# A change to a kernel

A Trainium2 kernel in Tile for eight cores. Each change is traced through the code before it is run; then its result is given, and at the end why.

## The inputs

From the reference program:

~~~python
D_MODEL = 2048
BATCH = 1
SEQ = 512
DEPTH = 1
CHUNK = 64
ATT_HEADS = 16
ATT_KV_HEADS = 4
ATT_GROUP = ATT_HEADS // ATT_KV_HEADS
ATT_HEAD_DIM = 64
ATT_Q_WIDTH = ATT_HEADS * ATT_HEAD_DIM
ATT_KV_WIDTH = ATT_KV_HEADS * ATT_HEAD_DIM
WINDOW = 128
WINDOW_CHUNKS = WINDOW // CHUNK
HG_HEADS = 8
HG_KEY_DIM = 128
HG_VAL_DIM = 128
HG_K_WIDTH = HG_HEADS * HG_KEY_DIM
HG_V_WIDTH = HG_HEADS * HG_VAL_DIM
D_FF = 5504
CONV_WIDTH = 3
N_MOD = 6
EPS = 1e-6
IN_SPLIT_SIZES = (ATT_Q_WIDTH, ATT_KV_WIDTH, ATT_KV_WIDTH, HG_K_WIDTH, HG_K_WIDTH, HG_V_WIDTH, HG_V_WIDTH, D_MODEL, D_MODEL)
IN_WIDTH = ATT_Q_WIDTH + 2 * ATT_KV_WIDTH + 2 * HG_K_WIDTH + 2 * HG_V_WIDTH + 2 * D_MODEL
kernel_name = 'hybrid_swa_sink_hgrn2_convffn_block'
_drawn_inputs = setup_float32
def setup_float32(seed: int = 0) -> dict:
    key = jax.random.key(0)
    ks = jax.random.split(key, 20)
    f32 = jnp.float32
    def dense(k, shape, fan_in):
        return jax.random.normal(k, shape, f32) * fan_in ** -0.5
    def gain(k, shape):
        return 1.0 + 0.02 * jax.random.normal(k, shape, f32)
    return {
        'x': jax.random.normal(ks[0], (BATCH, SEQ, D_MODEL), f32),
        'c': jax.random.normal(ks[1], (BATCH, D_MODEL), f32),
        'w_mod': dense(ks[2], (DEPTH, D_MODEL, N_MOD * D_MODEL), D_MODEL),
        'b_mod': 0.02 * jax.random.normal(ks[3], (DEPTH, N_MOD * D_MODEL), f32),
        'pre_mix_norm': gain(ks[4], (DEPTH, D_MODEL)),
        'w_in': dense(ks[5], (DEPTH, D_MODEL, IN_WIDTH), D_MODEL),
        'attn_sinks': jax.random.normal(ks[6], (DEPTH, ATT_HEADS), f32),
        'hg_lower_bounds': 0.1 * jax.random.normal(ks[7], (DEPTH + 1, HG_K_WIDTH), f32),
        'hg_out_norm': gain(ks[8], (DEPTH, HG_V_WIDTH)),
        'w_branch_a': dense(ks[9], (DEPTH, ATT_Q_WIDTH, D_MODEL), ATT_Q_WIDTH),
        'w_branch_b': dense(ks[10], (DEPTH, HG_V_WIDTH, D_MODEL), HG_V_WIDTH),
        'w_out': dense(ks[11], (DEPTH, D_MODEL, D_MODEL), D_MODEL),
        'post_mix_norm': gain(ks[12], (DEPTH, D_MODEL)),
        'pre_ffn_norm': gain(ks[13], (DEPTH, D_MODEL)),
        'w_ffn_up': dense(ks[14], (DEPTH, D_MODEL, 2 * D_FF), D_MODEL),
        'ffn_conv_w': dense(ks[15], (DEPTH, CONV_WIDTH, D_FF), CONV_WIDTH),
        'ffn_conv_b': 0.02 * jax.random.normal(ks[16], (DEPTH, D_FF), f32),
        'w_ffn_down': dense(ks[17], (DEPTH, D_FF, D_MODEL), D_FF),
        'post_ffn_norm': gain(ks[18], (DEPTH, D_MODEL)),
    }
def setup_float32(seed=0):
    import zlib
    import numpy as np
    out = dict(_drawn_inputs(seed))
    spreads = {}
    factors = {'pre_mix_norm': 4.715,
     'hg_lower_bounds': 8.0,
     'hg_out_norm': 6.868,
     'post_mix_norm': 5.176,
     'pre_ffn_norm': 13.019,
     'ffn_conv_b': 44.198,
     'post_ffn_norm': 71.17}
    for name, (base, spread) in spreads.items():
        noise = np.random.default_rng([zlib.crc32(name.encode()), seed]).standard_normal(out[name].shape)
        drawn = base * np.exp(spread * noise) if base else spread * noise
        out[name] = jnp.asarray(drawn.astype(out[name].dtype))
    for name, factor in factors.items():
        out[name] = (out[name] * factor).astype(out[name].dtype)
    return out
def setup_inputs():
    return {k: jnp.asarray(v).astype(jnp.bfloat16) for k, v in setup_float32(0).items()}
~~~

## The kernel

This version passes the check below. Parts that the changes do not touch are left out, as marked.

~~~python
import contextlib
import numpy as np
import concourse.bass as bass
from concourse import mybir
BF = mybir.dt.bfloat16
F32 = mybir.dt.float32
U16 = mybir.dt.uint16
I32 = mybir.dt.int32
A = mybir.AluOpType
AF = mybir.ActivationFunctionType
AX = mybir.AxisListType
G8 = [list(range(8))]
C8 = ("core_a", "core_b", "hbm")
EPS = 1e-6
D = 2048
T = 512
def input_shard_spec():
    return {
        "x": (None, None, C8),
        "pre_mix_norm": (None, C8),
        "post_mix_norm": (None, C8),
        "pre_ffn_norm": (None, C8),
# ... lines 23 to 33 left out
LEVELS = (64, 32, 16, 8, 4, 2, 1)
def constant_table():
    p = np.arange(128)[:, None]
    f = np.arange(128)[None, :]
    ident = (p == f)
    dist = np.abs(64 + (p % 64) - f)
    scan = np.tile(f != 0, (128, 4))
    masks = [ident] + [((p // (2 * h)) == (f // (2 * h))) & (p % (2 * h) < h) & (f % (2 * h) >= h) for h in LEVELS]
    return np.concatenate([m.astype(np.float32) for m in [ident, dist, scan, *masks]], axis=1)
def slope_table():
    head = 2 * np.arange(8)[None, :] + np.arange(128)[:, None] // 64
    return np.exp2(-8.0 * (head + 1) / 16).astype(np.float32)
def kernel(tc, ins, outs):
    nc = tc.nc
    import ml_dtypes
    V, S, P, PE, SY = nc.vector, nc.scalar, nc.gpsimd, nc.tensor, nc.sync
    out = outs[0][0]
    table = nc.inline_tensor(constant_table().astype(ml_dtypes.bfloat16), name="ctab")
    slopes = nc.inline_tensor(slope_table(), name="slopetab")
    pid = SY.partition_id()
    gpid = P.partition_id()
    with tc.sbuf_pool(name="sb", bufs=1) as sb, tc.psum_pool(name="ps", bufs=1) as ps, contextlib.ExitStack() as stack:
        pools = [sb]
        def t(shape, dt, name, tag=None, bufs=None, pool=None):
            kw = {}
            if tag:
                kw["tag"] = tag
            if bufs:
                kw["bufs"] = bufs
            return (pool or pools[-1]).tile(shape, dt, name=name, **kw)
        def phase(name):
            if len(pools) > 1:
                pools.pop()
                stack.close()
            pools.append(stack.enter_context(tc.sbuf_pool(name=name, bufs=1, reuse_waits="tile")))
        def acc(name, shape=(128, 512), dt=F32):
            return ps.tile(list(shape), dt, name=name, tag="acc", bufs=3)
        def mm(name, shape=(128, 512), dt=F32):
            return ps.tile(list(shape), dt, name=name, tag="mm", bufs=3)
        def tr(name, shape, dt=BF):
            return ps.tile(list(shape), dt, name=name, tag="tr", bufs=2)
        loads = []
        def follow(later, earlier, sync):
            kind = mybir.DependencyClass.Sync if sync else mybir.DependencyClass.NoSync
            tc.add_manual_dep(later.ins, earlier.ins.name, mybir.DependencyInfo(kind, mybir.DependencyReason.DATA), reason="order by hand")
        def load(dst, src, after=None, parts=1):
            n = dst.shape[1] // parts
            for i in range(parts):
                d = SY.dma_start(out=dst[:, i * n : i * n + n], in_=src[:, i * n : i * n + n])
                for one in loads[-2:-1] + [after] * (after is not None):
                    follow(d, one, True)
                loads.append(d)
        def table_set(name, after):
            p = S.preload_act_table_set(name)
            if after is not None:
                follow(p, after, False)
            return p
        first_set = table_set("natural_log_exp_and_others", None)
        xs = t([128, 4, 256], BF, "xs")
        SY.dma_start(out=xs[:], in_=ins["x"][0].rearrange("(a p) d -> p a d", p=128))
        ct = t([128, 128 + 128 + 512 + 8 * 128], BF, "ct")
        c16 = t([16, 128], BF, "c16")
        S.dma_start(out=c16[:], in_=ins["c"][0].rearrange("(k p) -> k p", p=128))
        S.dma_start(out=ct[:, 0:128], in_=table[:, 0:128])
        rows = t([10, 256], BF, "rows")
        P.dma_start(out=rows[0:6, :], in_=ins["b_mod"][0].rearrange("(m n) -> m n", m=6)[:, bass.ds(gpid * 256, 256)])
        for i, n in enumerate(["pre_mix_norm", "post_mix_norm", "pre_ffn_norm", "post_ffn_norm"]):
            P.dma_start(out=rows[6 + i : 7 + i, :], in_=ins[n][0:1, :])
# ... lines 102 to 107 left out
        def rsqrt(dst, src, scale):
            S.activation(out=dst, in_=src, func=AF.Ln, scale=scale, bias=epst[:])
            return S.activation(out=dst, in_=dst, func=AF.Exp, scale=-0.5)
        wmod = ins["w_mod"][0].rearrange("(h k p) (m n) -> p h k m n", p=128, m=6, h=2)
        wms = {}
        def load_mod(m, after=None):
            for h in range(2):
                w = t([128, 8, 256], BF, "wm%d_%d" % (m, h), tag="wm", bufs=4, pool=sb)
                load(w[:], wmod[:, h, :, m, bass.ds(pid * 256, 256)], after)
                wms[m, h] = w
        load_mod(1)
        load_mod(0)
        win = ins["w_in"][0].rearrange("(k p) n -> p k n", p=128)
        wis = {}
        def load_in(name, cols, after=None):
            w = t([128, 16, sum(n for n, _ in cols)], BF, "w_" + name, tag="w_" + name, pool=sb)
            o = 0
            for n, col in cols:
                load(w[:, :, o : o + n], win[:, :, bass.ds(col, n)], after, 2 if n > 64 else 1)
                o += n
            wis[name] = w
        load_in("ga", [(256, pid * 256 + 5632)])
        hT = [t([128, 8, T], BF, "hT%d" % j, tag="D%d" % j) for j in range(2)]
        oaG = t([128, 8, T], BF, "oaG", tag="E0")
        obG = t([128, 2, 8, 256], BF, "obG", tag="E1")
        mgG = [t([128, 2, 8, 256], BF, "mgG%d" % i) for i in range(2)]
        sxg = t([128, 8, 4], F32, "sxg")
        sg = [t([128, 8, 6], F32, "sg%d" % i) for i in range(2)]
        sc_all = t([128, 2, 4, 128], F32, "sc", tag="x1")
        gts = [t([128, T], BF, "gt%d" % i) for i in range(4)]
        mod1 = t([128, 2, 2], F32, "mod1")
        mod2 = t([128, 4, 2], F32, "mod2")
        uv = t([128, 2, 2], F32, "uv")
        a2 = t([128, 2], F32, "a2")
        eg = t([128, T], F32, "eg", tag="ub")
        cv = t([128, 6, 4], F32, "cv")
        ssx = t([128, 4], F32, "ssx")
        rx = t([128, 4], F32, "rx")
        wba = t([128, 8, 256], BF, "wba", tag="wba")
        wbb = t([128, 8, 256], BF, "wbb", tag="wbb")
        wo = t([128, 16, 256], BF, "wo", tag="wo")
        wus = [t([128, 16, 2, 256], BF, "wu%d" % i) for i in range(2)]
        pa = t([128, 8, 128], BF, "pa", tag="actT")
        fg = [t([128, 8], F32, "fg%d" % a) for a in range(4)]
        one = contextlib.ExitStack()
        opened_now = [None]
        def ready_after(trigger):
            for sig in opened_now[0].barrier_signals:
                kind = mybir.DependencyInfo(mybir.DependencyClass.NoSync, mybir.DependencyReason.DATA)
                tc.add_manual_dep(sig, trigger.ins.name, kind, reason="order by hand")
        def opened(outs_, sems, stream=None):
            cc = one.enter_context(tc.collective(replica_groups=G8, shared_outs=outs_, sems=sems, stream=stream))
            free = list(cc.sems)
            opened_now[0] = cc
            def exchange(dst, src, pat, **kw):
                sem = free.pop(0)
                inc = cc.remote_dma_broadcast_einops(dst, src, remote_sem=sem, repeat=pat, **kw)
                cc.wait_inc(sem, inc, acquire=[dst])
                return cc.last_trigger
            return exchange
        exchange = opened([sxg[:]], 36)
        ssp = t([128, 4], F32, "ssp")
        jx = t([128, 256], BF, "jx", tag="xj")
        for a in range(4):
            V.scalar_tensor_tensor(out=jx[:], in0=xs[:, a, :], scalar=1.0, in1=xs[:, a, :], op0=A.mult, op1=A.mult, accum_out=ssp[:, a : a + 1])
        exchange(sxg[:], ssp[:], "R p f -> S p R f")
        one.close()
        exchange = opened([hT[0][:], hT[1][:], oaG[:], obG[:], mgG[0][:]], 7)
        ce = t([16, 128], F32, "ce")
        S.activation(out=ce[:], in_=c16[:], func=AF.Exp, scale=-1.0)
        V.tensor_scalar(out=ce[:], in0=ce[:], scalar1=1.0, scalar2=None, op0=A.add)
        V.reciprocal(out=ce[:], in_=ce[:])
        cs = t([16, 128], BF, "cs")
        V.tensor_tensor(out=cs[:], in0=ce[:], in1=c16[:], op=A.mult)
        pc = tr("pc", [128, 16])
        PE.transpose(pc[:], cs[:], ident[0:16, 0:16])
        cT = t([128, 16], BF, "cT")
        V.tensor_copy(out=cT[:], in_=pc[:])
        pv = tr("pv", [128, 2, 10])
        for j in range(2):
            PE.transpose(pv[:, j, :], rows[:, 128 * j : 128 * j + 128], ident[0:10, 0:10])
        vec = t([128, 2, 10], F32, "vec")
        V.tensor_copy(out=vec[:], in_=pv[:])
        def modulation(m, dst, after=None):
            pm = tr("pm", (128, 2, 2), F32)
            for h in range(2):
                for j in range(2):
                    for k in range(8):
                        one_ = PE.matmul(pm[:, h, j : j + 1], wms[m, h][:, k, 128 * j : 128 * j + 128], cT[:, 8 * h + k : 8 * h + k + 1], start=k == 0, stop=k == 7)
                        if after is not None:
                            follow(one_, after, False)
            V.tensor_tensor(out=dst, in0=pm[:, 0, :], in1=vec[:, :, m], op=A.add)
            V.tensor_tensor(out=dst, in0=dst, in1=pm[:, 1, :], op=A.add)
        V.tensor_reduce(out=ssx[:], in_=sxg[:].rearrange("p r f -> p f r"), axis=AX.X, op=A.add)
        rsqrt(rx[:], ssx[:], 1.0 / D)
        px = [mm("px%d" % j) for j in range(2)]
        for a in range(4):
            dg = t([128, 128], BF, "dg", bufs=2)
            V.tensor_scalar(out=dg[:], in0=ident, scalar1=rx[:, a : a + 1], scalar2=None, op0=A.mult)
            for j in range(2):
                PE.matmul(px[j][:, a * 128 : a * 128 + 128], xs[:, a, 128 * j : 128 * j + 128], dg[:], start=True, stop=True)
        modulation(1, mod1[:, 1, :])
        modulation(0, mod1[:, 0, :])
        V.scalar_tensor_tensor(out=mod1[:, 1, :], in0=mod1[:, 1, :], scalar=1.0, in1=vec[:, :, 6], op0=A.add, op1=A.mult)
        hown = [t([128, T], BF, "hown%d" % j, tag="ho%d" % j) for j in range(2)]
        S.activation(out=hown[0][:], in_=px[0][:], func=AF.Identity, scale=mod1[:, 1, 0:1], bias=mod1[:, 0, 0:1])
        hready = V.tensor_scalar(out=hown[1][:], in0=px[1][:], scalar1=mod1[:, 1, 1:2], scalar2=mod1[:, 0, 1:2], op0=A.mult, op1=A.add)
        for j in range(2):
            exchange(hT[j][:], hown[j][:], "R p f -> S p R f")
        load_in("f", [(128, pid * 128 + 1536)], hready)
        load_in("q", [(128, pid * 128 + 2560)])
        load_in("kv", [(64, (pid >> 1) * 64 + 1024), (64, (pid >> 1) * 64 + 1280)])
        load_in("a", [(128, pid * 128)])
        load_in("i", [(128, pid * 128 + 3584)])
        load_in("g", [(128, pid * 128 + 4608)])
        load_in("gb", [(256, pid * 256 + 7680)])
        load_mod(2)
        load(wba[:], ins["w_branch_a"][0].rearrange("(k p) n -> p k n", p=128))
        load(wbb[:], ins["w_branch_b"][0].rearrange("(k p) n -> p k n", p=128))
        load_mod(4)
        load(wo[:], ins["w_out"][0].rearrange("(k p) n -> p k n", p=128), parts=2)
        wup = ins["w_ffn_up"][0].rearrange("(k p) (c n) -> p k c n", p=128, c=2)
        def load_up(i, c, after=None):
            n = 256 if i < 2 else 176
            load(wus[i][:, :, c, :], wup[:, :, c, bass.ds(pid * 688 + 256 * i, n)], after, 2)
        load_up(0, 0)
        proj_start = []
        def project(name, o, lo=0, n=T):
            a = acc("z" + name)
            for j in range(2):
                for r in range(8):
                    ins_ = PE.matmul(a[:, 0:n], wis[name][:, 2 * r + j, o : o + 128], hT[j][:, r, lo : lo + n], start=j + r == 0, stop=j + r == 8)
                    proj_start.append(ins_)
            return a[:, 0:n]
        def exp_neg(dst, z, after=None):
            S.activation(out=dst, in_=z, func=AF.Exp, scale=-1.0)
            clamp = V.tensor_scalar(out=dst, in0=dst, scalar1=2.0**60, scalar2=None, op0=A.min)
            if after is not None:
                follow(clamp, after, False)
        def gate(i, lo, n, after=None):
            z = project("ga" if i < 2 else "gb", 128 * (i % 2), lo, n)
            ge = t([128, T], F32, "ge", tag="ge", pool=sb)
            exp_neg(ge[:, 0:n], z, after)
            S.activation(out=ge[:, 0:n], in_=ge[:, 0:n], func=AF.Ln, bias=1.0)
            return S.activation(out=gts[i][:, lo : lo + n], in_=ge[:, 0:n], func=AF.Exp, scale=-1.0)
        gate(0, 0, T)
        def later(**kw):
            follow(P.dma_start(**kw), proj_start[0], True)
        hgr = t([3, 128], BF, "hgr")
        sinkb = t([128, 1], BF, "sinkb")
# ... lines 258 to 262 left out
        slope = t([128, 1], F32, "slope")
        later(out=slope[:], in_=slopes[:, bass.ds(gpid, 1)])
        later(out=ct[:, 128:1792], in_=table[:, 128:1792])
        later(out=cvr[0:3, :], in_=ins["ffn_conv_w"][0])
# ... lines 267 to 274 left out
        plb = tr("plb", [128, 3])
        PE.transpose(plb[:], hgr[:], ident[0:3, 0:3])
        lbv = t([128, 3], F32, "lbv", pool=sb)
        V.tensor_copy(out=lbv[:], in_=plb[:])
        ld = t([128, 1], F32, "ld")
        V.tensor_tensor(out=ld[:], in0=lbv[:, 1:2], in1=lbv[:, 0:1], op=A.subtract)
        lb2 = t([128, 2], F32, "lb2")
        S.activation(out=lb2[:, 0:1], in_=ld[:], func=AF.Exp)
        S.activation(out=lb2[:, 1:2], in_=ld[:], func=AF.Exp, scale=-1.0)
        V.tensor_scalar(out=lb2[:], in0=lb2[:], scalar1=1.0, scalar2=None, op0=A.add)
        V.reciprocal(out=lb2[:], in_=lb2[:])
# ... lines 286 to 288 left out
        S.activation(out=l1[:], in_=e1[:], func=AF.Ln, bias=1.0)
        lf = t([128, T], F32, "lf", tag="df", bufs=2)
        S.activation(out=lf[:], in_=e1[:], func=AF.Ln, scale=lb2[:, 0:1], bias=1.0)
        V.tensor_tensor(out=lf[:], in0=lf[:], in1=l1[:], op=A.subtract)
        bc = t([128, T], F32, "bc")
        V.tensor_tensor_scan(out=bc[:], data0=scanm, data1=lf[:], initial=0.0, op0=A.mult, op1=A.add)
        S.activation(out=l1[:], in_=l1[:], func=AF.Exp, scale=-1.0)
        kT = t([128, T], BF, "kT")
        V.tensor_tensor(out=kT[:], in0=e1[:], in1=l1[:], op=A.mult)
# ... lines 298 to 300 left out
        S.activation(out=eq[:], in_=eq[:], func=AF.Ln, bias=1.0)
        S.activation(out=eq[:], in_=eq[:], func=AF.Exp, scale=-1.0)
        qT = t([128, T], BF, "qT")
        V.scalar_tensor_tensor(out=qT[:], in0=eq[:], scalar=lb2[:, 1:2], in1=zq, op0=A.mult, op1=A.mult)
        def level(i, kk, qq):
            s = mm("lev", (128, 4, 128))
            for a in range(4):
                PE.matmul(s[:, a, :], kk[:, a * 128 : a * 128 + 128], qq[:, a * 128 : a * 128 + 128], start=True, stop=True)
            m = masks[i].bitcast(U16)
            if i == 0:
                V.copy_predicated(out=pt[:], mask=m.unsqueeze(1).to_broadcast([128, 4, 128]), data=s[:])
            else:
                h = LEVELS[i - 1]
                half = lambda v: v.rearrange("p a (n h) -> p a n h", h=2 * h)[:, :, :, h : 2 * h]
# ... lines 315 to 317 left out
        def decay_level(i):
# ... lines 319 to 321 left out
            df = t([128, n, 2 * h], F32, "df", tag="df", bufs=2)
            (P if i >= 2 else V).tensor_tensor(out=df[:], in0=bv, in1=bv[:, :, h - 1 : h].to_broadcast([128, n, 2 * h]), op=A.subtract)
            ee = t([128, n, 2 * h], BF, "ee", tag="ee", bufs=2)
            S.activation(out=ee[:, :, h : 2 * h], in_=df[:, :, h : 2 * h], func=AF.Exp)
# ... lines 326 to 334 left out
        level(0, kT, qT)
        k2 = t([128, T], BF, "k2", tag="ho0", pool=sb)
        S.activation(out=k2[0:64, :], in_=zkv[0:64, :], func=AF.Copy)
        S.activation(out=k2[64:128, :], in_=zkv[0:64, :], func=AF.Copy)
        vT = t([128, T], BF, "vT", tag="vT")
        S.activation(out=vT[64:128, :], in_=zkv[64:128, :], func=AF.Copy)
# ... lines 341 to 343 left out
        S.activation(out=qa[:], in_=zqa, func=AF.Copy)
# ... lines 345 to 347 left out
        V.tensor_scalar(out=bias[:], in0=dist, scalar1=slope[:], scalar2=-1.0, op0=A.mult, op1=A.mult)
        sink = t([128, 1], F32, "sink")
        V.tensor_copy(out=sink[:], in_=sinkb[:])
# ... lines 351 to 356 left out
        S.activation(out=va[0:64, 0, :], in_=pvt[0:64, 0, :], func=AF.Copy)
        S.activation(out=va[:, 1:8, :], in_=pvt[:, 1:8, :], func=AF.Copy)
        mx = t([128, 8], F32, "mx")
        scs = []
        for hf in range(2):
# ... lines 362 to 369 left out
            if hf == 0:
                V.memset(sc[:, 0, 64:128], -1e30)
                V.scalar_tensor_tensor(out=sc[:, 0, 0:64], in0=s[:, 0, 0:64], scalar=0.125, in1=bias[:, 64:128], op0=A.mult, op1=A.add)
                V.scalar_tensor_tensor(out=sc[:, 1:4, :], in0=s[:, 1:4, :], scalar=0.125, in1=bias[:].unsqueeze(1).to_broadcast([128, 3, 128]), op0=A.mult, op1=A.add)
            else:
                V.scalar_tensor_tensor(out=sc, in0=s[:], scalar=0.125, in1=bias[:].unsqueeze(1).to_broadcast([128, 4, 128]), op0=A.mult, op1=A.add)
            V.tensor_reduce(out=mx[:, 4 * hf : 4 * hf + 4], in_=sc, axis=AX.X, op=A.max)
            scs.append(sc)
        decay_level(3)
        nm = t([128, 8], F32, "nm")
        V.tensor_scalar(out=nm[:], in0=mx[:], scalar1=sink[:], scalar2=-1.0, op0=A.max, op1=A.mult)
# ... lines 381 to 384 left out
        S.activation(out=es[:], in_=nm[:], func=AF.Exp, bias=sink[:])
        zv = acc("zv", (128, 4, 128))
        for a in range(4):
            for j in range(2):
                for r in range(8):
                    PE.matmul(zv[:, a, :], hT[j][:, r, a * 128 : a * 128 + 128], wis["i"][:, 2 * r + j, :], start=j + r == 0, stop=j + r == 8)
        modulation(2, mod2[:, 0, :])
        V.tensor_tensor(out=uv[:, 0, :], in0=mod2[:, 0, :], in1=vec[:, :, 7], op=A.mult)
        vt = t([128, 4, 128], BF, "vt")
        S.activation(out=vt[:], in_=zv[:], func=AF.Copy)
        decay_level(4)
        V.tensor_tensor(out=den[:], in0=den[:], in1=es[:], op=A.add)
        V.reciprocal(out=den[:], in_=den[:])
        V.tensor_tensor(out=pa[:, 0:5, :], in0=pa[:, 0:5, :], in1=den[:, 0:5].unsqueeze(2).to_broadcast([128, 5, 128]), op=A.mult)
        P.tensor_tensor(out=pa[:, 5:8, :], in0=pa[:, 5:8, :], in1=den[:, 5:8].unsqueeze(2).to_broadcast([128, 3, 128]), op=A.mult)
        pp = tr("pp", [128, 8, 128])
        for c in range(8):
            PE.transpose(pp[:, c, :], pa[:, c, :], ident)
        paT = t([128, 8, 128], BF, "paT")
        V.tensor_copy(out=paT[:], in_=pp[:])
        poa = mm("poa")
        for c in range(8):
            w = 64 if c == 0 else 128
            for h in range(2):
                PE.matmul(poa[64 * h : 64 * h + 64, 64 * c : 64 * c + 64], va[0:w, c, :], paT[0:w, c, 64 * h : 64 * h + 64], start=True, stop=True)
        oa = t([128, T], BF, "oa", tag="vT")
        S.activation(out=oa[:], in_=poa[:], func=AF.Copy)
        exchange(oaG[:], oa[:], "R p f -> S p R f")
        zg = project("g", 0)
        modulation(4, mod2[:, 2, :])
        V.scalar_tensor_tensor(out=a2[:], in0=mod2[:, 2, :], scalar=1.0, in1=vec[:, :, 8], op0=A.add, op1=A.mult)
# ... lines 416 to 418 left out
        V.tensor_tensor(out=dl[:], in0=b3, in1=b3[:, :, 127:128].to_broadcast([128, 4, 128]), op=A.subtract)
        ek = t([128, 4, 128], BF, "ek", tag="ee", bufs=2)
        S.activation(out=ek[:], in_=dl[:], func=AF.Exp, scale=-1.0)
        kh = t([128, 4, 128], BF, "kh", tag="kq", bufs=2)
        V.tensor_tensor(out=kh[:], in0=kT[:].rearrange("p (a s) -> p a s", a=4), in1=ek[:], op=A.mult)
        dec = t([128, 4], F32, "dec")
        S.activation(out=dec[:], in_=b3[:, :, 127], func=AF.Exp)
        pk = tr("pk", [128, 3, 128])
        for a in range(3):
            PE.transpose(pk[:, a, :], kh[:, a, :], ident)
        kh2 = t([128, 3, 128], BF, "kh2")
        V.tensor_copy(out=kh2[:], in_=pk[:])
        pg = mm("pg", (128, 3, 128))
        for a in range(3):
            PE.matmul(pg[:, a, :], kh2[:, a, :], vt[:, a, :], start=True, stop=True)
        eb = t([128, T], BF, "eb", tag="ee", bufs=2)
        S.activation(out=eb[:], in_=bc[:], func=AF.Exp)
        qh = t([128, T], BF, "qh")
        V.tensor_tensor(out=qh[:], in0=qT[:], in1=eb[:], op=A.mult)
        st = t([128, 3, 128], F32, "st", tag="f0")
        stb = t([128, 3, 128], BF, "stb")
        V.tensor_copy(out=st[:, 0, :], in_=pg[:, 0, :])
        for a in (1, 2):
            V.scalar_tensor_tensor(out=st[:, a, :], in0=st[:, a - 1, :], scalar=dec[:, a : a + 1], in1=pg[:, a, :], op0=A.mult, op1=A.add)
        V.tensor_copy(out=stb[:], in_=st[:])
        decay_level(6)
        exp_neg(eg[:], zg)
        S.activation(out=eg[:], in_=eg[:], func=AF.Ln, bias=1.0)
        zgs = t([128, T], BF, "zgs", tag="ho0", pool=sb)
        V.tensor_scalar(out=zgs[:], in0=zg, scalar1=lbv[:, 2:3], scalar2=None, op0=A.mult)
        po = mm("po", (128, 4, 128))
        for a in range(4):
            PE.matmul(po[:, a, :], vt[:, a, :], pt[:, a, :], start=True, stop=a == 0)
            if a:
                PE.matmul(po[:, a, :], stb[:, a - 1, :], qh[:, a * 128 : a * 128 + 128], start=False, stop=True)
        osq = t([128, T], BF, "osq", tag="kq", bufs=2)
        pof = po[:].rearrange("p a s -> p (a s)")
        S.activation(out=osq[:], in_=pof, func=AF.Square)
        pn = mm("pn")
        PE.matmul(pn[:], ones[:], osq[:], start=True, stop=True)
        rn = t([128, T], F32, "rn", tag="f1")
        S.activation(out=rn[:], in_=pn[:], func=AF.Ln, bias=epst[:])
        V.scalar_tensor_tensor(out=rn[:], in0=rn[:], scalar=0.5, in1=eg[:], op0=A.mult, op1=A.add)
        S.activation(out=rn[:], in_=rn[:], func=AF.Exp, scale=-1.0)
        og = t([128, T], F32, "og", tag="f0")
        V.tensor_tensor(out=og[:], in0=zgs[:], in1=pof, op=A.mult)
        ob = t([128, T], BF, "ob", tag="qa")
        for hf in range(2):
            cols = slice(hf * 256, hf * 256 + 256)
            V.tensor_tensor(out=ob[:, cols], in0=og[:, cols], in1=rn[:, cols], op=A.mult)
            exchange(obG[:, hf], ob[:, cols], "R p f -> S p R f")
        gate(2, 0, 256)
        gate(3, 0, 256)
        mga = t([128, 2, T], BF, "mga", tag="wm", bufs=4, pool=sb)
        for j in range(2):
            ya = acc("ya")
            for k in range(8):
                PE.matmul(ya[:], wba[:, k, 128 * j : 128 * j + 128], oaG[:, k, :], start=k == 0, stop=k == 7)
            V.tensor_tensor(out=mga[:, j, :], in0=ya[:], in1=gts[j][:], op=A.mult)
        phase("late")
        x1 = t([128, 4, 256], F32, "x1", tag="x1", pool=sb)
        ub = t([128, 2, 256], F32, "ub", tag="ub", pool=sb)
        wus.append(t([128, 16, 2, 176], BF, "wu2"))
        identf = t([128, 128], F32, "identf", pool=sb)
        V.tensor_copy(out=identf[:], in_=ident)
        last_yb = [None]
        last_mg = [None]
        last_send = [None]
        def branch(hf, after):
            cols = slice(hf * 256, hf * 256 + 256)
            mg = t([128, 2, 256], BF, "mg", bufs=2)
            for j in range(2):
                yb = acc("yb", (128, 256))
                for k in range(8):
                    last_yb[0] = PE.matmul(yb[:], wbb[:, k, 128 * j : 128 * j + 128], obG[:, hf, k, :], start=k == 0, stop=k == 7)
                    follow(last_yb[0], after, False)
                m1 = t([128, 258], F32, "m1", tag="apad", bufs=2)
                V.tensor_tensor(out=m1[:, 0:256], in0=yb[:], in1=gts[2 + j][:, cols], op=A.mult)
                last_mg[0] = V.tensor_tensor(out=mg[:, j, :], in0=m1[:, 0:256], in1=mga[:, j, cols], op=A.add)
                last_send[0] = exchange(mgG[hf][:, j], mg[:, j, :], "R p f -> S p R f")
        def broadcast_row(i, after=None):
            pu = mm("pu", (128, 256))
            for j in range(2):
                ubc = t([128, 128], F32, "ubc", bufs=2)
                V.tensor_copy(out=ubc[:], in_=uv[:, i, j : j + 1].to_broadcast([128, 128]))
                one_ = PE.matmul(pu[:, 128 * j : 128 * j + 128], ubc[:], identf[:], start=True, stop=True)
                if after is not None:
                    follow(one_, after, False)
            V.tensor_copy(out=ub[:, i, :], in_=pu[:])
            return one_
        zus = {}
        last_ln = [None]
        last_z = [None]
        last_stat = [None]
        last_xn = [None, None]
        last_h2 = [None]
        def out_proj(hf, after=None):
            stat = t([128, 6], F32, "stat", bufs=2)
            zu = t([128, 2, 256], F32, "zu", tag="zu", bufs=2)
            zs = [mm("z", (128, 256)) for a in range(2)]
            for j in range(2):
                for a in range(2):
                    for q in range(8):
                        last_z[0] = PE.matmul(zs[a][:], mgG[hf][:, j, q, a * 128 : a * 128 + 128], wo[:, 2 * q + j, :], start=j + q == 0, stop=j + q == 8)
                        if after is not None:
                            follow(last_z[0], after, False)
            for a in range(2):
                z = zs[a]
                jk = t([128, 256], BF, "jk", tag="xj", pool=sb)
                S.activation(out=jk[:], in_=z[:], func=AF.Square, accum_out=stat[:, 3 * a : 3 * a + 1])
                V.tensor_tensor(out=zu[:, a, :], in0=z[:], in1=ub[:, 0, :], op=A.mult)
                jk2 = t([128, 256], BF, "jk2", tag="jk2")
                V.scalar_tensor_tensor(out=jk2[:], in0=zu[:, a, :], scalar=2.0, in1=xs[:, 2 * hf + a, :], op0=A.mult, op1=A.mult, accum_out=stat[:, 3 * a + 1 : 3 * a + 2])
                jk3 = t([128, 256], BF, "jk3", tag="xj", pool=sb)
                last_stat[0] = S.activation(out=jk3[:], in_=zu[:, a, :], func=AF.Square, accum_out=stat[:, 3 * a + 2 : 3 * a + 3])
            zus[hf] = zu
            return stat
        def second_norm(hf, after=None):
            zu = zus[hf]
            ss = t([128, 2, 3], F32, "ss", bufs=2)
            V.tensor_reduce(out=ss[:].rearrange("p a b -> p (a b)"), in_=sg[hf][:].rearrange("p r f -> p f r"), axis=AX.X, op=A.add)
            rz = t([128, 2], F32, "rz", bufs=2)
            rsqrt(rz[:], ss[:, :, 0], 1.0 / D)
            t1 = t([128, 2], F32, "t1", bufs=2)
            for a in range(2):
                V.scalar_tensor_tensor(out=t1[:, a : a + 1], in0=ss[:, a, 2:3], scalar=rz[:, a : a + 1], in1=ss[:, a, 1:2], op0=A.mult, op1=A.add)
            for a in range(2):
                V.scalar_tensor_tensor(out=t1[:, a : a + 1], in0=t1[:, a : a + 1], scalar=rz[:, a : a + 1], in1=ssx[:, 2 * hf + a : 2 * hf + a + 1], op0=A.mult, op1=A.add)
            clamp = V.tensor_scalar(out=t1[:], in0=t1[:], scalar1=0.0, scalar2=None, op0=A.max)
            rsqrt(t1[:], t1[:], 1.0 / D)
            h2 = t([128, 2, 256], BF, "h2", tag="ho0", pool=sb)
            xn = t([128, 2, 256], BF, "xn", tag="ho1", pool=sb)
            ph = tr("ph", [128, 2, 256])
            for a in range(2):
                follow(V.scalar_tensor_tensor(out=x1[:, 2 * hf + a, :], in0=zu[:, a, :], scalar=rz[:, a : a + 1], in1=xs[:, 2 * hf + a, :], op0=A.mult, op1=A.add), clamp, False)
                if a == 0:
                    last_xn[1] = S.activation(out=xn[:, a, :], in_=x1[:, 2 * hf + a, :], func=AF.Copy, scale=t1[:, a : a + 1])
                else:
                    last_xn[0] = V.tensor_scalar(out=xn[:, a, :], in0=x1[:, 2 * hf + a, :], scalar1=t1[:, a : a + 1], scalar2=None, op0=A.mult)
                for j in range(2):
                    one_ = PE.transpose(ph[:, j, a * 128 : a * 128 + 128], xn[:, a, j * 128 : j * 128 + 128], ident)
                    if after is not None:
                        follow(one_, after, False)
            last_h2[0] = V.tensor_scalar(out=h2[:, 0, :], in0=ph[:, 0, :], scalar1=a2[:, 0:1], scalar2=mod2[:, 1, 0:1], op0=A.mult, op1=A.add)
            last_ln[0] = S.activation(out=h2[:, 1, :], in_=ph[:, 1, :], func=AF.Identity, scale=a2[:, 1:2], bias=mod2[:, 1, 1:2])
            for j in range(2):
                last_send[0] = exchange(h2G[hf][:, j], h2[:, j, :], "R p f -> S p R f")
            return one_
        branch(0, broadcast_row(0))
        load_mod(3, last_mg[0])
        load_up(0, 1)
        gate(2, 256, 256, last_mg[0])
        gate(3, 256, 256, last_mg[0])
        h2G = [t([128, 2, 8, 256], BF, "h2G%d" % i, tag="D%d" % i, pool=sb) for i in range(2)]
        act = [t([128, 2, 8, 256], BF, "act%d" % m, tag="w_g%s" % "ab"[m], pool=sb) for m in range(2)]
        actG = {(m, hf): act[m][:, hf] for m in range(2) for hf in range(2)}
        for m, names in ((2, "fq"), (3, ("kv", "a")), (4, "ig")):
            for hf in range(2):
                actG[m, hf] = t([128, 8, 256], BF, "act%d%d" % (m, hf), tag="w_" + names[hf], pool=sb)[:]
        fA = [t([128, 2, 8, 256], BF, "fA%d" % i, tag="E%d" % i, pool=sb) for i in range(2)]
        actT = t([128, 3, T], BF, "actT", tag="actT", pool=sb)
        one.close()
        exchange = opened(
            [mgG[1][:], h2G[0][:], h2G[1][:], sg[0][:], sg[1][:], actT[:], *(a[:] for a in act), *(actG[m, hf] for m in (2, 3, 4) for hf in range(2))], 20, "late"
        )
        ready_after(last_send[0])
        stat = out_proj(0)
        sg0_send = exchange(sg[0][:], stat[:], "R p f -> S p R f")
        branch(1, last_z[0])
        modulation(3, mod2[:, 1, :], last_yb[0])
        turned = second_norm(0)
        load_up(1, 0, last_ln[0])
        stat = out_proj(1, turned)
        exchange(sg[1][:], stat[:], "R p f -> S p R f")
        load_up(1, 1, last_stat[0])
        load_up(2, 0)
        load_up(2, 1)
        load_mod(5)
        pcv = tr("pcv", [128, 6, 4])
        for m in range(6):
            lo = 128 * m if m < 5 else 624
            w = 128 if m < 5 else 64
            PE.transpose(pcv[0:w, m, :], cvr[:, lo : lo + w], ident[0:4, 0:4])
        V.tensor_copy(out=cv[:, 0:5, :], in_=pcv[:, 0:5, :])
        V.tensor_copy(out=cv[0:64, 5, :], in_=pcv[0:64, 5, :])
        atail = t([128, 6, 2], F32, "atail", pool=sb)
        last_gelu = [None]
        last_up = [None]
        gelu_set = [None]
        wdn = ins["w_ffn_down"][0].rearrange("(s f) n -> s f n", s=8)
        wds = []
        def load_down():
            for m in range(5):
                w = t([128, 8, 256], BF, "wd%d" % m, tag=("wba", "wbb", "wm", "wm", "wm")[m], bufs=4 if m > 1 else 1, pool=sb)
                load(w[:], wdn[:, 128 * m : 128 * m + 128, :].rearrange("s p n -> p s n"))
                wds.append(w)
            wdt = t([128, 3, 256], BF, "wdt", pool=sb)
            for s in range(8):
                SY.dma_start(out=wdt[16 * s : 16 * s + 16, :, :], in_=wdn[s, 640:688, :].rearrange("(q p) n -> p q n", p=16))
            return wdt
        wuts = []
        last_av = [None]
        def tail_weights():
            wut = t([128, 16, 2, 64], BF, "wut", tag="wo", pool=sb)
            follow(V.tensor_copy(out=wut[:], in_=wus[2][:, :, :, 112:176]), last_av[0], False)
            wuts.append(wut)
        def up_mat(hf, m, after=None):
            w = 128 if m < 5 else 64
            pu2 = acc("pu2", (128, 2, 256))
            if m < 5:
                for c in range(2):
                    for j in range(2):
                        for q in range(8):
                            last_up[0] = one_ = PE.matmul(pu2[:, c, :], wus[m // 2][:, 2 * q + j, c, 128 * (m % 2) : 128 * (m % 2) + 128], h2G[hf][:, j, q, :], start=j + q == 0, stop=j + q == 8)
                            if after is not None:
                                follow(one_, after, False)
                pa_, pb_ = pu2[:, 0, :], pu2[:, 1, :]
            else:
                for j in range(2):
                    for q in range(8):
                        last_up[0] = PE.matmul(pu2[:, 0, :], wuts[0][:, 2 * q + j].rearrange("p c n -> p (c n)"), h2G[hf][:, j, q, :], start=j + q == 0, stop=j + q == 8)
                pa_, pb_ = pu2[0:64, 0, :], pu2[64:128, 0, :]
            return pa_, pb_
        def up_finish(hf, m, pa_, pb_, after=()):
            w = 128 if m < 5 else 64
            apad = t([128, 258], F32, "apad", tag="apad", bufs=2)
            if hf == 0:
                head_op = V.memset(apad[:, 0:2], 0.0)
            else:
                head_op = V.tensor_copy(out=apad[0:w, 0:2], in_=atail[0:w, m, :])
            if last_av[0] is not None and (hf or m > 2):
                follow(head_op, last_av[0], False)
            if after:
                follow(head_op, after[0], False)
            cp = S.activation(out=apad[0:w, 2:258], in_=pa_, func=AF.Copy)
            if after:
                follow(cp, after[1], False)
            if hf == 0:
                V.tensor_copy(out=atail[0:w, m, :], in_=apad[0:w, 256:258])
            cvd = t([128, 256], F32, "cvd", tag="cvd", bufs=2)
            cv_op = V.tensor_scalar(out=cvd[0:w, :], in0=pa_, scalar1=cv[0:w, m, 2:3], scalar2=cv[0:w, m, 3:4], op0=A.mult, op1=A.add)
            if after:
                follow(cv_op, after[0], False)
            for i in (1, 0):
                V.scalar_tensor_tensor(out=cvd[0:w, :], in0=apad[0:w, i : i + 256], scalar=cv[0:w, m, i : i + 1], in1=cvd[0:w, :], op0=A.mult, op1=A.add)
            gl = t([128, 256], F32, "gl", tag="gl", bufs=2)
            last_gelu[0] = S.activation(out=gl[0:w, :], in_=cvd[0:w, :], func=AF.Gelu_apprx_tanh)
            follow(last_gelu[0], gelu_set[0], False)
            av = t([128, 256], BF, "av", tag="gt%d" % (m % 4), pool=sb)
            if m == 5:
                bs = t([64, 256], F32, "bs", tag="zu", bufs=2)
                S.activation(out=bs[:], in_=pb_, func=AF.Copy)
                pb_ = bs[:]
            last_av[0] = V.tensor_tensor(out=av[0:w, :], in0=gl[0:w, :], in1=pb_, op=A.mult)
            if m < 5:
                last_send[0] = exchange(actG[m, hf], av[:], "R p f -> S p R f")
            else:
                last_send[0] = exchange(actT[:, :, hf * 256 : hf * 256 + 256], av[16:64, :], "R (q p) f -> S (R p) q f", sizes={"p": 16})
        first = up_mat(0, 0)
        second = up_mat(0, 1)
        turned = second_norm(1, last_up[0])
        gelu_set[0] = table_set("gelu_apprx_tanh_and_others", last_ln[0])
        up_finish(0, 0, *first, after=tuple(last_xn))
        up_finish(0, 1, *second, after=(last_h2[0], last_ln[0]))
        for m in range(2, 6):
            if m == 3:
                tail_weights()
            up_finish(0, m, *up_mat(0, m, turned if m == 2 else None))
        wdt = load_down()
        row = None
        for m in range(6):
            up_finish(1, m, *up_mat(1, m, row))
            row = None
            if m == 0:
                modulation(5, mod2[:, 3, :], last_up[0])
                V.tensor_tensor(out=uv[:, 1, :], in0=mod2[:, 3, :], in1=vec[:, :, 9], op=A.mult)
            if m == 1:
                row = broadcast_row(1, last_up[0])
        one.close()
        exchange = opened([*(f[:] for f in fA), *(f[:] for f in fg)], 8, "last")
        ready_after(last_send[0])
        last_set = table_set("natural_log_exp_and_others", last_gelu[0])
        sqs, yus, exps, fos = [], [], [], []
        def finish(a, y):
            fr = t([128, 1], F32, "fr", bufs=2)
            rd = V.tensor_reduce(out=fr[:], in_=fg[a][:], axis=AX.X, op=A.add)
            ln = S.activation(out=fr[:], in_=fr[:], func=AF.Ln, scale=1.0 / D, bias=epst[:])
            follow(ln, last_set, False)
            if a < 3:
                follow(ln, sqs[a + 1], False)
                follow(rd, yus[a + 1], False)
            exps.append(S.activation(out=fr[:], in_=fr[:], func=AF.Exp, scale=-0.5))
            follow(exps[-1], last_set, False)
            fo = t([128, 256], BF, "fo", tag="gt%d" % a, pool=sb)
            fos.append(V.scalar_tensor_tensor(out=fo[:], in0=y[:], scalar=fr[:], in1=x1[:, a, :], op0=A.mult, op1=A.add))
            fG = fA[a // 2][:, a % 2]
            exchange(fG, fo[:], "R p f -> S p R f")
            SY.dma_start(out=out[a * 128 : a * 128 + 128, :], in_=fG.rearrange("p r f -> p (r f)"))
        held = []
        for a in range(4):
            hf = a // 2
            tk = slice(a % 2 * 128, a % 2 * 128 + 128)
            y = (mm if a < 2 else acc)("y", (128, 256))
            n = 0
            before = last_up[0]
            for m in range(5):
                for s in range(8):
                    follow(PE.matmul(y[:], actG[m, hf][:, s, tk], wds[m][:, s, :], start=n == 0, stop=False), before, False)
                    n += 1
            for q in range(3):
                last_up[0] = PE.matmul(y[:], actT[:, q, a * 128 : a * 128 + 128], wdt[:, q, :], start=False, stop=q == 2)
            fs = t([128, 1], F32, "fs", bufs=2)
            jk = t([128, 256], F32, "jkf", tag="gl", bufs=2)
            sqs.append(S.activation(out=jk[:], in_=y[:], func=AF.Square, accum_out=fs[:]))
            yu = t([128, 256], F32, "yu", tag="cvd", bufs=2)
            yus.append(V.tensor_tensor(out=yu[:], in0=y[:], in1=ub[:, 1, :], op=A.mult))
            if a > 1:
                follow(sqs[a], exps[a - 2], False)
                follow(yus[a], fos[a - 2], False)
            exchange(fg[a][:], fs[:], "R p f -> S p (R f)")
            held.append(yu)
            if a:
                finish(a - 1, held[a - 1])
        finish(3, held[3])
        one.close()
~~~

## The check

Each version is built for the chip and then run in the instruction-level simulator with its race detector on. The run must end, and the outputs must be finite and agree with the reference within bounds. A version can fail by a data race, a semaphore race, a deadlock, NaN or inf, wrong values, a read of memory that it has not written, or a refusal by the build. The simulator fills memory that was never written with NaN and refuses most reads of bytes that still belong to an earlier tile. Tile gives a tile its slot at its first write; tiles of one tag take their slots in the order in which the code first writes them, while other ready work may be reordered; a deadlock over slots is found when the kernel is built. The race detector takes semaphore waits and drains, with what follows from them, as order. Queue order serves between TensorE's matmuls and transposes, except in the row-tile case below; on another engine it does not order a compute instruction's write after an earlier compute instruction's read, whatever the distance. It also counts as data races, when nothing orders them, two engines on one PSUM bank and 32-partition quadrant, reads included; two matmuls from different row tiles of one tiling mode into one bank and quadrant; and two Pool instructions in which different Q7 cores both read or both write the same 16 partitions, the cores being counted from each operand's start partition. A wait on an engine's compute instruction covers its earlier compute instructions. Most reads of SBUF or PSUM bytes last written under another tensor's name are refused, padding included.

## Change 1, to the kernel above

~~~diff
--- before.py
+++ after.py
@@ -616,12 +616,7 @@
             for s in range(8):
                 SY.dma_start(out=wdt[16 * s : 16 * s + 16, :, :], in_=wdn[s, 640:688, :].rearrange("(q p) n -> p q n", p=16))
             return wdt
-        wuts = []
         last_av = [None]
-        def tail_weights():
-            wut = t([128, 16, 2, 64], BF, "wut", tag="wo", pool=sb)
-            follow(V.tensor_copy(out=wut[:], in_=wus[2][:, :, :, 112:176]), last_av[0], False)
-            wuts.append(wut)
         def up_mat(hf, m, after=None):
             w = 128 if m < 5 else 64
             pu2 = acc("pu2", (128, 2, 256))
@@ -636,7 +631,7 @@
             else:
                 for j in range(2):
                     for q in range(8):
-                        last_up[0] = PE.matmul(pu2[:, 0, :], wuts[0][:, 2 * q + j].rearrange("p c n -> p (c n)"), h2G[hf][:, j, q, :], start=j + q == 0, stop=j + q == 8)
+                        last_up[0] = PE.matmul(pu2[:, 0, :], wus[2][:, 2 * q + j, :, 112:176], h2G[hf][:, j, q, :], start=j + q == 0, stop=j + q == 8)
                 pa_, pb_ = pu2[0:64, 0, :], pu2[64:128, 0, :]
             return pa_, pb_
         def up_finish(hf, m, pa_, pb_, after=()):
@@ -681,8 +676,6 @@
         up_finish(0, 0, *first, after=tuple(last_xn))
         up_finish(0, 1, *second, after=(last_h2[0], last_ln[0]))
         for m in range(2, 6):
-            if m == 3:
-                tail_weights()
             up_finish(0, m, *up_mat(0, m, turned if m == 2 else None))
         wdt = load_down()
         row = None
~~~

### Trace

1. The diff, hunk by hunk.
 - Hunk 1 drops `wuts` and `tail_weights()`: the tile `wut` (tag `wo`, pool `sb`, [128,16,2,64] bf16), its Vector copy out of `wus[2][:, :, :, 112:176]`, and the NoSync edge from that copy to `last_av[0]`. `last_av = [None]` stays.
 - Hunk 2 gives the m = 5 matmul the stationary operand `wus[2][:, 2 * q + j, :, 112:176]` in place of the flattened `wut` row. Output `pu2[:, 0, :]` and moving operand are unchanged.
 - Hunk 3 drops the call at m == 3.

2. Names. The printed uses of `wuts` were the append and the m = 5 matmul; both are gone. `last_av` is still bound before `up_finish` reads it. `wus[2]` exists because `wus.append(...)` runs right after `phase("late")`, behind the two entries `wu0` and `wu1`.

3. Are the bytes written under that name? `load_up(2, 0)` and `load_up(2, 1)` take n = 176 and write `wus[2][:, :, c, :]` in two parts of 8 k-rows each. Together they write all 16 x 2 x 176 elements per partition. Columns 112 to 175 are local columns 624 to 687, the same range that was copied before. The first m = 5 matmul (j = 0, q = 0) reads row 0, a middle one (j = 1, q = 0) row 1, the last (j = 1, q = 7) row 15. All are loaded, and Tile orders each read after its DMA. At m = 4 the matmuls already read `wus[2]` columns 0 to 127 of every row, on the same engine.

4. Values. The old operand was `(c n)` with c outer: columns 0 to 63 from c = 0, columns 64 to 127 from c = 1. The new pattern has free dims [176, 2] and [1, 64] from offset 352*(2q+j)+112, so it walks the same elements in the same order. Output partitions 0 to 63 and 64 to 127 still feed `pu2[0:64, 0, :]` and `pu2[64:128, 0, :]`. The send of `av[16:64]` is untouched, and the bf16 copy did no rounding.

5. Is a stationary operand with two free dims legal? Dim 0 is the full 128 partitions, stepping one tensor row; the later dims are element steps inside that row. The last element of row 15 ends at 15*352 + 176 + 175 = 5631, and the row has 5632, so nothing runs past the end. The Trainium skill's SBUF page says an operand is one start address with step/count pairs, and reports stationary reads with an extra later dim working. A start of 2*(352k+112) bytes is a multiple of two. The count is 2*64 = 128 columns, matching 128 output partitions. The fast weight load's chunking of a split column pattern is not spelled out in the Trainium skill; no printed line refuses the form. This remains the residual doubt.

6. Could anything overwrite `wus[2]` before the hf = 1, m = 5 read? Its tag `wu2` in pool `late` has no second tile in the printed code, and `phase` is not called again. `load_down` writes tags `wba`, `wbb`, `wm` and `wdt`. Nothing lands on `wu2`, so the longer lifetime meets no writer.

7. Slots and space. `wo` was 16*256*2 = 8192 bytes and `wut` 4096 bytes in that one slot; `wo` alone keeps the 8192. No tile now needs the release of `wo`, so a slot wait disappears and none is added.

8. Did the removed copy order anything else? It read `wus[2]`, waited for the `wo` readers in `out_proj`, and was read by PE. The `apad` head operations still follow `last_av[0]` by their own lines. Each `acc` slot's reuse still depends on the readers of the previous `pu2`, which Tile tracks. `gl`, `cvd` and `zu` keep their users. No exchange, semaphore count or barrier edge named the copy.

9. PSUM. The m = 5 matmuls still use one bank through K = 128, M = 128, so there is one row tile and a single start over the group. The Activation copy and Vector reads of `pu2` follow the last matmul as before.

10. Weighing. `decay_level`, `level` and the shard spec are partly left out, but do not decide this. No missing write, unordered access or slot cycle was found. The riskiest new access is the split stationary pattern; its bytes are closed by `load_up(2, 0)` and `load_up(2, 1)`, its form by the in-row steps of step 5. The forecast is a pass, with a refusal of the two-dim stationary operand as the chief alternative.

Verdict before the run: it passes the check (chance of passing: 75 in 100).

### Result

The version was refused by the build.

~~~text
AssertionError: matmul: the stationary operand (lhsT) lowers to [[5632, 128], [176, 2], [1, 64]], which must be a [K, M] pattern with exactly one free dimension (got 3 dims including the partition dim); slice or rearrange lhsT so its free dims merge (the compiler back end: "RHS AP can only have one free dimension")
~~~

## Trying a fix

Step 5 of the trace raised this form only as a doubt and judged it legal. The message gives the lowered `lhsT` as [[5632, 128], [176, 2], [1, 64]]: 128 partitions at a row of 16*2*176 = 5632, then c with step 176 and count 2, then 64 columns. The free dims merge only if the c step is 64; here it is 176. The change set this off by passing `wus[2][:, 2 * q + j, :, 112:176]`; in the dropped `wut` the c step was 64. A repair has to supply one free dimension without the copy. Repacking the tile would not serve simply, since m = 4 also reads columns 112 to 127. One matmul per c does: 64 columns each, to partitions 0 to 63 and 64 to 127. No other printed stationary operand has this split.

~~~diff
--- before.py
+++ after.py
@@ -630,7 +630,8 @@
                 pa_, pb_ = pu2[:, 0, :], pu2[:, 1, :]
             else:
-                for j in range(2):
-                    for q in range(8):
-                        last_up[0] = PE.matmul(pu2[:, 0, :], wus[2][:, 2 * q + j, :, 112:176], h2G[hf][:, j, q, :], start=j + q == 0, stop=j + q == 8)
+                for c in range(2):
+                    for j in range(2):
+                        for q in range(8):
+                            last_up[0] = PE.matmul(pu2[64 * c : 64 * c + 64, 0, :], wus[2][:, 2 * q + j, c, 112:176], h2G[hf][:, j, q, :], start=j + q == 0, stop=j + q == 8)
                 pa_, pb_ = pu2[0:64, 0, :], pu2[64:128, 0, :]
             return pa_, pb_
~~~

Each stationary slice is now [128, 64] with a single free dimension, and `poa` already writes 64-partition outputs at 0 and 64. The two groups share a bank but use different quadrants, so neither `start` clears the other's bits. All operands span 128 input partitions, so there is one row tile and queue order serves. The readers keep their partitions, and the last c = 1 matmul remains `last_up[0]`. The remaining risk is a fault that the build refusal hid, perhaps in reordered work once the copy is gone. Chance of passing: 90 in 100.

The patched version passed the check.

The run confirms that one stationary slice per c builds, and that the two 64-partition groups in one bank pass the check; the patched version was not run on a chip. The patch cures the fault and adds no order. It gives up the single 128-column pass: each m = 5 call now issues 32 matmuls in place of 16. The change's aim, no `wut` copy, is kept in full.

## Why change 1 failed

The message itself states the deciding rule: `lhsT` must be a [K, M] pattern with exactly one free dimension. Two free dims with counts above 1, like [176, 2] and [1, 64] here, merge only where the outer step equals the inner count times the inner step. Before the change the `wut` copy protected this line: it packed both halves so that `rearrange("p c n -> p (c n)")` gave one run of 128.

On a chip. The build refuses this version, so no program exists and nothing reaches a chip.

The trace in hindsight. Step 5 failed. Step 4 had formed the right pattern, "free dims [176, 2] and [1, 64] from offset 352*(2q+j)+112", and step 5 accepted it because the Trainium skill's SBUF page reports stationary reads with a later step. That measurement speaks of how the chip addresses a later step of one row; whether the build accepts a stationary operand with two free dims is a separate question, which the message answers. "no printed line refuses the form" then took the absence of a printed rule as permission, though the step kept a residual doubt. Step 10 repeated the mistake in "its form by the in-row steps of step 5": staying inside the row settles the addresses, not the number of free dims.

The printed code gave the hint: the copy into `wut` changed no value, only the layout, and its use flattened c and n explicitly. The m < 5 branch fixes c in `wus[m // 2][:, 2 * q + j, c, ...]`, the form that the patched version gives m = 5 too. A Vector copy kept for that purpose called for asking what the flattening bought. Step 4's values and step 5's bounds, last element 5631 in a row of 5632, recount correctly. Step 10 did name this refusal as the chief alternative.

To carry over. When a change feeds a matmul's stationary operand (outside `perf_mode=DoubleRow`, which takes a 3D pattern) straight from a larger tile in place of a packed copy, work out the steps of its free dims: two with counts above 1, like [176, 2] and [1, 64] here, do not merge unless the outer step equals the inner count times the inner step, and the build refuses more than one free dimension.
